# A change to a kernel

A Trainium2 kernel in raw Bass. Each change is traced through the code before it is run; then its result is given, and at the end why.

## The inputs

From the reference program:

~~~python
D_MODEL = 1024
BATCH = 1
SEQ = 1024
DEPTH = 1
CHUNK = 64
D_MIX = D_MODEL
D_A = D_MIX // 2
H_A = 4
C_A = D_A // H_A
MIX_BLOCK = 128
D_B = D_MIX - D_A
HEAD_DIM = 64
H_B = D_B // HEAD_DIM
KV_B = 2
GQA = H_B // KV_B
WINDOW = 128
WIN_CHUNKS = WINDOW // CHUNK
N_BUCKETS = 32
MAX_DISTANCE = 128
IN_WIDTH = 2 * D_A + D_B + 2 * KV_B * HEAD_DIM
D_FF = -(-8 * D_MODEL // (3 * 256)) * 256
EPS = 1e-6
NEG = -1e30
kernel_name = "hybrid_sgu_swa_sink_t5_trunk"
_drawn_inputs = setup_inputs
def setup_inputs(seed: int = 0) -> dict:
    key = jax.random.key(seed)
    ks = jax.random.split(key, 18)
    f32 = jnp.float32
    nrm = lambda k, shape, s: jax.random.normal(k, shape, f32) * s
    return {
        "x": nrm(ks[0], (BATCH, SEQ, D_MODEL), 1.0),
        "mix_norm_g": 1.0 + nrm(ks[1], (DEPTH, D_MODEL), 0.05),
        "w_in": nrm(ks[2], (DEPTH, D_MODEL, IN_WIDTH), D_MODEL ** -0.5),
        "sgu_ln_g": 1.0 + nrm(ks[3], (DEPTH, D_A), 0.05),
        "sgu_ln_b": nrm(ks[4], (DEPTH, D_A), 0.02),
        "sgu_w": nrm(ks[5], (DEPTH, H_A, MIX_BLOCK, MIX_BLOCK), MIX_BLOCK ** -0.5),
        "sgu_b": 1.0 + nrm(ks[6], (DEPTH, H_A, MIX_BLOCK), 0.1),
        "sinks": nrm(ks[7], (DEPTH, H_B), 0.5),
        "rel_bias": nrm(ks[8], (N_BUCKETS, H_B), 0.5),
        "group_norm_g": 1.0 + nrm(ks[9], (DEPTH, D_MIX), 0.05),
        "w_out": nrm(ks[10], (DEPTH, D_MIX, D_MODEL), D_MIX ** -0.5),
        "ffn_norm_g": 1.0 + nrm(ks[11], (DEPTH, D_MODEL), 0.05),
        "w_gate": nrm(ks[12], (DEPTH, D_MODEL, D_FF), D_MODEL ** -0.5),
        "w_up": nrm(ks[13], (DEPTH, D_MODEL, D_FF), D_MODEL ** -0.5),
        "w_down": nrm(ks[14], (DEPTH, D_FF, D_MODEL), D_FF ** -0.5),
        "final_norm_g": 1.0 + nrm(ks[15], (D_MODEL,), 0.05),
    }
def setup_inputs(seed=0):
    import zlib
    import numpy as np
    out = dict(_drawn_inputs(seed))
    spreads = {}
    factors = {'sgu_ln_g': 11.454, 'sgu_ln_b': 27.865, 'sinks': 46.696, 'sgu_b': 3.105}
    for name, (base, spread) in spreads.items():
        noise = np.random.default_rng([zlib.crc32(name.encode()), seed]).standard_normal(out[name].shape)
        drawn = base * np.exp(spread * noise) if base else spread * noise
        out[name] = __import__('jax').numpy.asarray(drawn.astype(out[name].dtype))
    for name, factor in factors.items():
        out[name] = (out[name] * factor).astype(out[name].dtype)
    return out
~~~

## The kernel

This version passes the check below. Parts that the changes do not touch are left out, as marked.

~~~python
import concourse.bass as bass
from concourse import mybir
from contextlib import ExitStack
def bucket_runs(chunk, window, n_buckets, max_distance):
    nb = n_buckets // 2
    exact = nb // 2
    assert max_distance == exact * 2 ** ((nb - exact) // 2)
    def bucket(rel):
        n = abs(rel)
        far = n if n < exact else min(exact + (n * n // (exact * exact)).bit_length() - 1, nb - 1)
        return (nb if rel > 0 else 0) + far
    runs = []
    for at, rel in enumerate(range(1 - window, chunk)):
# ... lines 14 to 18 left out
def hybrid_trunk_layer(nc, x, xT, mix_gT, w_in, sgu_ln_g, sgu_ln_b, sgu_w, sgu_b, sinks, rel_bias,
                       group_norm_g, w_out, ffn_norm_g, w_gate, w_up, w_down, final_norm_g, out):
    F32, F32R = mybir.dt.float32, mybir.dt.float32r
    ALU, ACT, AX = mybir.AluOpType, mybir.ActivationFunctionType, mybir.AxisListType
    P = 128
    ROWS, D = x.shape
    T = ROWS // P
    K = D // P
    DA = sgu_ln_g.shape[0]
    HA = sgu_w.shape[0]
    NBUCK, HB = rel_bias.shape
    DH = (D - DA) // HB
    KV = 2
    G = HB // KV
# ... lines 33 to 39 left out
    EPS, NEG = 1e-6, -1e30
# ... lines 41 to 43 left out
    assert T == 8 and K == 8 and HA == 4 and G == 4 and D == 2 * C and DA == C
    BASE = -(-(nc.sbuf_usable_end - nc.sbuf_bytes_remaining) // 64) * 64
    def at(name, kb, shape, dtype=F32):
        n = 4
        for s in shape[1:]:
            n *= s
        offset = BASE + int(kb * 1024)
        assert offset + n <= nc.sbuf_usable_end, name
        return nc.alloc_sbuf_tensor_at(name, shape, dtype, offset=offset)
# ... lines 53 to 57 left out
    v_sb = [at(f"v_sb{s}", 112 + 2 * s, [P, DA]) for s in range(4)]
# ... lines 59 to 64 left out
    vn = at("vn", 168, [P, T, DA])
    bsB = at("bsB", 188, [P, HA, P])
    sgu_raw = at("sgu_raw", 190, [P, HA, P])
    ya_raw = [at(f"ya_raw{s}", 186 + 2 * s, [P, C]) for s in range(2)]
    roots = [at("roots0", 184, [P, C]), at("roots1", 190, [P, C])]
    kT, vT = at("kT", 192, [P, CH + ROWS]), at("vT", 196.25, [P, CH + ROWS])
    ident = at("ident", 200.5, [P, P])
    small = at("small", 201, [P, 256])
    sgu_wT, Bc = at("sgu_wT", 202, [P, HA, P]), at("Bc", 204, [P, HA, P])
    NV = K + 2 * HA
    vecs, ones = at("vecs", 206, [NV, P]), at("ones", 206.5, [P, P])
    qT = [at("qT0", 168, [P, NCH // 2, G, CH]), at("qT1", 0, [P, NCH // 2, G, CH])]
    V2 = at("V2", 176, [P, NCH, KV, DH])
    bias = at("bias", 188, [P, KV, 2, WIN])
    S = at("S", 8, [P, KV, 2, 2, WIN])
# ... lines 80 to 85 stand in the diff
    woB_raw = [at(f"woB_raw{j}", 144 + 4 * j, [P, D]) for j in range(4)]
    xr = [at(f"xr{s}", a, [P, D]) for s, a in enumerate((160, 164, 26))]
    x2n = at("x2n", 196.25, [P, D])
    ffn_gB = at("ffn_gB", 202, [P, D])
    x2_sq_last = at("x2_sq_last", 16, [P, D])
    QT = HT
    B11 = at("B11", 128, [P, QT, 2, 4, P], F32R)
    B21 = at("B21", 144, [P, QT, 2, 4, P], F32R)
    T14_raw, T14_lo = at("T14_raw", 96, [P, QT, 2, 4, P]), at("T14_lo", 96, [P, QT, 2, 4, P], F32R)
    T23_raw, T23_lo = at("T23_raw", 112, [P, QT, 2, 4, P]), at("T23_lo", 112, [P, QT, 2, 4, P], F32R)
    B22_raw, B22_lo = at("B22_raw", 0, [P, QT, 4, P]), at("B22_lo", 0, [P, QT, 4, P], F32R)
    COMBO_RAW = {"T1": T14_raw[:, :, 0], "T4": T14_raw[:, :, 1], "T2": T23_raw[:, :, 0], "T3": T23_raw[:, :, 1], "B22": B22_raw[:]}
# ... lines 98 to 122 left out
    rb_hi = [at(f"rb_hi{n}", a + 6, [P, C], F32R) for n, a in enumerate(SLOTS_AT)]
    Y = at("Y", 32, [P, T, D])
    fin_g = at("fin_g", 168, [P, D])
    junk = at("junk", 172, [P, D])
    c0 = [0]
    def cols(n):
        c0[0] += n
        assert c0[0] <= 256
        return small[:, c0[0] - n:c0[0]]
    gains = cols(NV)
    grp_g, ln_g, ln_b = gains[:, 0:K], gains[:, K:K + HA], gains[:, K + HA:NV]
# ... lines 134 to 140 stand in the diff
    late = at("late", 207, [P, 64])
    ssq2, ms2, rstd2 = late[:, 0:T], late[:, T:2 * T], late[:, 2 * T:3 * T]
    ssq_f, ms_f, rstd_f = late[:, 3 * T:4 * T], late[:, 4 * T:5 * T], late[:, 5 * T:6 * T]
    ssq_h, ms_h = late[:, 6 * T:6 * T + HT], late[:, 6 * T + HT:7 * T]
    bias_dram = nc.dram_tensor("bias_by_offset", [CH, HB, KW], F32, kind="Internal")
    x2_dram = nc.dram_tensor("x2_rows", [T, P, D], F32, kind="Internal")
    a_dram = {n: nc.dram_tensor(f"act_{n}", [IT, P, C], F32, kind="Internal") for n in ("A11", "A12", "A22", "S1", "S2", "S3", "S4")}
    wT_dram = nc.dram_tensor("w_down_T", [IT, 4, P, C], F32, kind="Internal")
    xt = x.rearrange("(t p) d -> t p d", p=P)
    assert tuple(xT.shape) == (2, K, P, C) and tuple(mix_gT.shape) == (P, K)
    ot = out.rearrange("(t p) d -> t p d", p=P)
# ... lines 152 to 156 left out
    COL = {"k": 2 * DA + HB * DH, "v": 2 * DA + HB * DH + KV * DH}
# ... lines 158 to 160 left out
    UNITS += [(f"q{t}", h) for h in range(2) for t in range(G)]
# ... lines 162 to 201 left out
    with ExitStack() as ctx:
        ps = ctx.enter_context(nc.psum_tensor("ps", [P, 8, C], F32))
        def sem(name):
            return ctx.enter_context(nc.semaphore(name))
        ident_set, ident_ready, consts_ready, zero_ready = (sem(n) for n in ("ident_set", "ident_ready", "consts_ready", "zero_ready"))
        wv0_in, rel_in, setup_in, ffng_in, fin_in = (
            sem(n) for n in ("wv0_in", "rel_in", "setup_in", "ffng_in", "fin_in"))
        bias_out, bias_in, rel_built = sem("bias_out"), sem("bias_in"), sem("rel_built")
        setup_T, gains_ready, wT_copied, wT_ready, rowsum_done, Bc_ready, sinks_ready = (
            sem(n) for n in ("setup_T", "gains_ready", "wT_copied", "wT_ready", "rowsum_done", "Bc_ready", "sinks_ready"))
        x_in = [sem(f"x_in{s}") for s in range(4)]
        x_sq, x_mse, x_rstd, rstd_T, roots_ready, hT_hi_ready, hT_ready = (
            sem(n) for n in ("x_sq", "x_mse", "x_rstd", "rstd_T", "roots_ready", "hT_hi_ready", "hT_ready"))
        block_in = [sem(f"block_in{k}") for k in range(K)]
        LOADED = [16 if k == 0 else 32 for k in range(K)]
        wv_hi_ready, wv_split = sem("wv_hi_ready"), sem("wv_split")
        va_done, v_ready, v_bn, v_stats, v_mse, v_rstd, vn_ready = (
            sem(n) for n in ("va_done", "v_ready", "v_bn", "v_stats", "v_mse", "v_rstd", "vn_ready"))
        raw_in = [sem(f"raw_in{s}") for s in range(2)]
        item_hi, item_split, unit_done, unit_out = (sem(n) for n in ("item_hi", "item_split", "unit_done", "unit_out"))
        mix_done, ya_mixed, u_ready, ya_mul, ya_hi_ready, ya_ready, ya_T, ya_squared, ssqA_ready, msA_ready, rA_ready = (
            sem(n) for n in ("mix_done", "ya_mixed", "u_ready", "ya_mul", "ya_hi_ready", "ya_ready", "ya_T", "ya_squared",
                             "ssqA_ready", "msA_ready", "rA_ready"))
        vwin_T, vwin_ready = sem("vwin_T"), sem("vwin_ready")
# ... lines 226 to 233 stand in the diff
        x2_stored = [sem(f"x2_stored{s}") for s in range(3)]
        out_done, out_added, x2_sq, ms2_ready, rstd2_ready, x2n_ready, h2_T, h2_ready = (
            sem(n) for n in ("out_done", "out_added", "x2_sq", "ms2_ready", "rstd2_ready", "x2n_ready", "h2_T",
                             "h2_ready"))
        A11_in, A12_in, A2_in = ([sem(f"{n}_in{m}") for m in range(2)] for n in ("A11", "A12", "A2"))
        w_hi_ready, w_split, w_summed = sem("w_hi_ready"), sem("w_split"), sem("w_summed")
        T2_raw, T4_raw, combo_raw, combo_hi, combo_ready = (sem(n) for n in ("T2_raw", "T4_raw", "combo_raw", "combo_hi", "combo_ready"))
        prod_done, copied, c_summed, silu_done, a_ready, a_summed = (
            sem(n) for n in ("prod_done", "copied", "c_summed", "silu_done", "a_ready", "a_summed"))
        A11_out = [sem(f"A11_out{n}") for n in range(2)]
        A22_out, A12_S_out = sem("A22_out"), sem("A12_S_out")
        wd_in, wd_summed, wd_out = sem("wd_in"), sem("wd_summed"), sem("wd_out")
        step_in = [sem(f"step_in{n}") for n in range(NSLOT)]
        y_in, step_hi, step_split, step_done, prod_out, y_added = (
            sem(n) for n in ("y_in", "step_hi", "step_split", "step_done", "prod_out", "y_added"))
        half_sq, half_mse = sem("half_sq"), sem("half_mse")
        x2n_half = sem("x2n_half")
        ssq_ready, fin_mse, fin_rstd, fin_ready, stored = (sem(n) for n in ("ssq_ready", "fin_mse", "fin_rstd", "fin_ready", "stored"))
        block = ctx.enter_context(nc.Block())
        @block.sync
        def _(sp):
# ... lines 255 to 262 left out
            def item_load(n):
# ... lines 264 to 269 left out
                else:
                    col = COL[c] if c in COL else (0 if c[0] == "u" else 2 * DA) + int(c[1]) * P
                    if c[0] == "q":
                        src = [w_in_k[:, :, 2 * DA + g * G * DH + int(c[1]) * DH:2 * DA + g * G * DH + (int(c[1]) + 1) * DH] for g in range(KV)]
# ... lines 274 to 278 left out
            for k in range(K):
                sp.dma_start(wv_raw[k // 2][:, k % 2, :], w_in_k[:, k, DA:2 * DA]).then_inc(block_in[k] if k else wv0_in, 16)
# ... lines 281 to 283 left out
            sp.dma_start(vecs[0:HA, :], group_norm_g[0:DA].rearrange("(k p) -> k p", p=P)).then_inc(setup_in, 16)
            sp.dma_start(vecs[HA:K, :].rearrange("t (g d) -> t g d", g=KV),
                         group_norm_g[DA:D].rearrange("(g t d) -> t g d", g=KV, t=G)).then_inc(setup_in, 16)
# ... lines 287 to 318 left out
            for t in range(G):
                for g in range(KV):
                    row = DA + (g * G + t) * DH
# ... lines 322 to 343 left out
            for r in range(T):
# ... lines 345 to 354 left out
                if r == 5:
# ... lines 356 to 360 left out
                    sp.wait_ge(pv_done, T)
# ... lines 362 to 481 left out
        def _(pool):
            nc.gpsimd.memset(ident[:], 0.0).then_inc(ident_set, 1)
            nc.gpsimd.memset(minus_half, -0.5).then_inc(consts_ready, 1)
            pool.wait_ge(ident_set, 1)
            nc.gpsimd.affine_select(out=ident[:], in_=ident[:], compare_op=ALU.not_equal, fill=1.0, base=0,
                                    pattern=[[-1, P]], channel_multiplier=1).then_inc(ident_ready, 1)
            def root(src, ms, dst, n, mse, done, value):
                nc.gpsimd.tensor_scalar(ms, src, 1.0 / n, EPS, ALU.mult, ALU.add).then_inc(mse, 1)
                pool.wait_ge(mse, value)
                nc.gpsimd.tensor_tensor(dst, ms, minus_half[:, 0:dst.shape[1]], ALU.pow).then_inc(done, 1)
            def x_roots(h):
                cs = slice(HT * h, HT * h + HT)
                pool.wait_ge(x_sq, HT * h + HT)
                root(ssq_x[:, cs], ms_x[:, cs], rstd_x[:, cs], D, x_mse, x_rstd, h + 1)
            def v_root(r):
                pool.wait_ge(v_stats, r + 1)
                nc.gpsimd.tensor_scalar(ms_v[:, r:r + 1], mv_v[:, 2 * r + 1:2 * r + 2], EPS, None, ALU.add).then_inc(v_mse, 1)
                pool.wait_ge(v_mse, r + 1)
                nc.gpsimd.tensor_tensor(rstd_v[:, r:r + 1], ms_v[:, r:r + 1], minus_half[:, 0:1], ALU.pow).then_inc(v_rstd, 1)
            pool.wait_ge(consts_ready, 1)
            nc.gpsimd.memset(ones[:], 1.0).then_inc(zero_ready, 1)
# ... lines 503 to 518 left out
            root(ssqA, msA, rA, DA, msA_ready, rA_ready, 1)
            def w_sum(i, n, m):
                sub = nc.gpsimd.tensor_tensor
                if n == "S1":
# ... lines 523 to 525 left out
                    sub(w_r["P5", m][:], A21s[m][:], A22s[m][:], ALU.add).then_inc(w_summed, 1)
# ... lines 527 to 530 left out
                    else:
                        pool.wait_ge(A12_in[m], 32)
                    pool.wait_ge(w_summed, summed_at(i, "S1", m))
                    sub(w_r["P6", m][:], w_r["P5", m][:], (w_r["P1", m] if i else A11x[m])[:], ALU.subtract).then_inc(w_summed, 1)
                elif n == "S3":
                    if i:
                        pool.wait_ge(prod_done, done_at(i - 1, "P7", m))
                    sub(w_r["P7", m][:], (w_r["P1", m] if i else A11x[m])[:], A21s[m][:], ALU.subtract).then_inc(w_summed, 1)
                else:
                    pool.wait_ge(A12_in[m], 16 * (i + 2))
                    if i:
                        pool.wait_ge(prod_done, done_at(i - 1, "P3", m))
# ... lines 543 to 550 stand in the diff
                        w_sum(0, n, m)
# ... lines 552 to 557 stand in the diff
                n = 4 * q
                pool.wait_ge(wd_in, 32 * (q + 1))
                for d, x, y in ((1, 1, 0), (3, 3, 1), (2, 2, 3), (0, 3, 0)):
                    nc.gpsimd.tensor_tensor(wd[:, d, :], wd[:, x, :], wd[:, y, :], ALU.subtract).then_inc(wd_summed, 1)
                    n += 1
                    pool.wait_ge(wd_summed, n)
            def a_sums(i):
                pool.wait_ge(a_ready, 4 * i + 3)
                if i:
                    pool.wait_ge(A12_S_out, 80 * i)
                nc.gpsimd.tensor_tensor(Q1[:], U2[:], U5[:], ALU.add).then_inc(a_summed, 1)
                if i:
# ... lines 570 to 579 left out
            root(ssq2[:, T - 1:T], ms2[:, T - 1:T], rstd2[:, T - 1:T], D, ms2_ready, rstd2_ready, T)
# ... lines 581 to 596 left out
            for r in range(HT):
                pool.wait_ge(ssq_ready, r + 1)
                root(ssq_f[:, r:r + 1], ms_f[:, r:r + 1], rstd_f[:, r:r + 1], D, fin_mse, fin_rstd, r + 1)
            pool.wait_ge(half_sq, HT)
            nc.gpsimd.tensor_scalar(ms_h, ssq_h, 1.0 / D, EPS, ALU.mult, ALU.add).then_inc(half_mse, 1)
            pool.wait_ge(half_mse, 1)
            for r in range(HT, T):
                pool.wait_ge(ssq_ready, r + 1)
                nc.gpsimd.tensor_scalar(ms_f[:, r:r + 1], ssq_f[:, r:r + 1], 1.0 / D, ms_h[:, r - HT:r - HT + 1], ALU.mult, ALU.add).then_inc(fin_mse, 1)
                pool.wait_ge(fin_mse, r + 1)
                nc.gpsimd.tensor_tensor(rstd_f[:, r:r + 1], ms_f[:, r:r + 1], minus_half[:, 0:1], ALU.pow).then_inc(fin_rstd, 1)
        @block.tensor
        def _(pe):
            mm = nc.tensor.matmul
            def split_mm(dst, lhs, rhs, start, stop, onto=False):
                mm(dst, lhs[0], rhs[0], start=start, stop=False, skip_group_check=onto)
                mm(dst, lhs[0], rhs[1], start=False, stop=False, skip_group_check=onto)
                return mm(dst, lhs[1], rhs[0], start=False, stop=stop, skip_group_check=onto)
# ... lines 615 to 623 left out
            def roots_T(h):
                pe.wait_ge(x_rstd, h + 1)
                pe.wait_ge(v_ready, HT * h + 3 + h)
                for t in range(HT):
                    r = HT * h + t
                    last = nc.tensor.transpose(ps[:, ROOT_BANK[h], t * P:(t + 1) * P], rstd_x[:, r:r + 1].to_broadcast([P, P]), ident[:])
                last.then_inc(rstd_T, 1)
            pe.wait_ge(ident_ready, 1)
            for n in range(WARM):
                nc.tensor.transpose(ps[:, 0, 0:P], ident[:], ident[:])
            pe.wait_ge(hT_hi_ready, 1)
            pe.wait_ge(wv_hi_ready, 1)
            for t in range(HT):
                mm(ps[:, t, :], hT_hi[0][:, 0, t * P:(t + 1) * P], wv_hi[:, 0], start=True, stop=False)
            pe.wait_ge(wv_split, 1)
            for t in range(HT):
                mm(ps[:, t, :], hT_hi[0][:, 0, t * P:(t + 1) * P], wv_lo[:, 0], start=False, stop=False)
            pe.wait_ge(hT_ready, 1)
            for t in range(HT):
                mm(ps[:, t, :], hT_lo[0][:, 0, t * P:(t + 1) * P], wv_hi[:, 0], start=False, stop=False)
            for k in range(1, K):
                gate_block(0, k)
                if k == 5:
                    pe.wait_ge(setup_in, 112)
                    for h in range(HA):
                        last = nc.tensor.transpose(ps[:, 5, h * P:(h + 1) * P], sgu_raw[:, h, :], ident[:])
                    last.then_inc(setup_T, 1)
                    nc.tensor.transpose(ps[:, 4, 0:NV], vecs[:], ident[0:NV, 0:NV]).then_inc(setup_T, 1)
            pe.wait_ge(gains_ready, 1)
            pe.wait_ge(wT_copied, 1)
            for k in range(K):
                gate_block(1, k)
                if k == 4:
# ... lines 657 to 659 left out
                    mm(ps[:, 3, :], ones[:], sgu_wT[:].rearrange("q h p -> q (h p)"), start=True, stop=True).then_inc(rowsum_done, 1)
# ... lines 661 to 672 left out
            def spatial(m):
# ... lines 674 to 679 left out
                for t in range(HT):
                    last = mm(ps[:, MIX_BANK[m % 2], t * P:(t + 1) * P], vn[:, HT * half + t, h * P:(h + 1) * P], sgu_wT[:, h, :], start=True, stop=True)
                last.then_inc(mix_done, 1)
            def ya_rows(m):
# ... lines 684 to 686 left out
                for t in range(HT):
                    last = nc.tensor.transpose(ps[:, 4 + m % 2, t * P:(t + 1) * P], ya_raw[m % 2][:, t * P:(t + 1) * P], ident[:])
                last.then_inc(ya_T, 1)
            def value_windows(w):
# ... lines 691 to 694 left out
                for c in range(4):
                    a = (4 * w + c) * CH
                    last = nc.tensor.transpose(ps[:, 3 + w, c * P:(c + 1) * P], vT[:, a:a + WIN], ident[:])
# ... lines 698 to 716 left out
            def logits(r):
# ... lines 718 to 724 left out
                for ci in range(2):
                    c = 2 * r + ci
                    for tp in range(2):
                        for g in range(KV):
                            rows = slice(g * DH, (g + 1) * DH)
                            q = qT[r // HT][rows, c % (NCH // 2), 2 * tp:2 * tp + 2, :].rearrange("p t q -> p (t q)")
                            last = mm(ps[:, 3 + g, (2 * ci + tp) * P:(2 * ci + tp + 1) * P], q, kT[rows, c * CH:c * CH + WIN],
                                      start=True, stop=True)
                last.then_inc(logits_done, 1)
            def probs_T(r, ci):
                pe.wait_ge(pn_ready, r + 1)
                if ci == 1:
                    pe.wait_ge(pT_ready, 2 * r + 1)
                for g in range(KV):
                    for tp in range(2):
                        last = nc.tensor.transpose(ps[:, 5, (2 * g + tp) * P:(2 * g + tp + 1) * P], S[:, g, ci, tp, :], ident[:])
                last.then_inc(p_T, 1)
# ... lines 742 to 758 stand in the diff
            unit(NQ1 + 2)
            probs_T(0, 0)
            unit(NQ1 + 3)
            probs_T(0, 1)
            logits(1)
            values(0)
            def out_unit(r, n):
                u = out_at(r, n) - 1
                h = n % 2
                if u >= 3:
                    pe.wait_ge(out_added, u - 2)
                elif u < 2:
                    pe.wait_ge(unit_out, NU - 1 + u)
                if n < 2:
                    lhs = [ya[:, r, hl] for hl in range(2)]
                    rhs = (woA_hi, woA_lo)
                else:
                    pe.wait_ge(yb_ready, r + 1)
                    lhs = [yb[r % 2][:, hl] for hl in range(2)]
                    rhs = (woB_hi, woB_lo)
                cs = slice(h * C, (h + 1) * C)
                for k in range(4):
                    if n == 2 and r == 0:
                        pe.wait_ge(woB_split, k + 1)
                    last = split_mm(ps[:, u % 3, :], (lhs[0][:, k, :], lhs[1][:, k, :]), (rhs[0][:, k, cs], rhs[1][:, k, cs]), k == 0, k == 3)
                last.then_inc(out_done, 1)
            def h2_transposed(r, kh):
                if r == T - 1 and kh == 0:
                    pe.wait_ge(x2n_half, 1)
                else:
                    pe.wait_ge(x2n_ready, r + 1)
                if r == T - 2 and kh:
                    pe.wait_ge(out_added, out_at(T - 2, 3))
                elif r == T - 1:
                    pe.wait_ge(out_added, out_at(T - 1, 2 + kh))
                elif r or kh:
                    pe.wait_ge(h2_ready, 2 * r + kh)
                for k in range(4):
                    a = (4 * kh + k) * P
# ... lines 798 to 815 stand in the diff
                    if 0 < r < T - 2:
                        h2_transposed(r - 1, 0)
                    out_unit(r + 1, 1)
                    if r == T - 2:
                        h2_transposed(r - 1, 0)
                    values(r + 1)
                    if 0 < r < T - 2:
                        h2_transposed(r - 1, 1)
# ... lines 824 to 832 stand in the diff
                    if p in ("P1", "P2"):
                        pe.wait_ge(h2_ready, 2 * HT)
                    else:
                        pe.wait_ge(combo_ready, HT + ("P6", "P5", "P7", "P3", "P4").index(p))
                if p == "P1":
                    if i >= 2 and m == 0:
                        pe.wait_ge(silu_done, 4 * (i - 2) + 4)
                    if i >= 2 and m == 1:
                        pe.wait_ge(a_ready, 4 * (i - 2) + 4)
                    if i == 0 and m == 0:
                        pe.wait_ge(s_added, 2 * T + 1)
                    if i == 1:
                        pe.wait_ge(h2_ready, 2 * T)
                elif p == "P2":
                    if i:
                        pe.wait_ge(c_summed, 6 * (i - 1) + 1 + m)
# ... lines 849 to 855 stand in the diff
                    if i:
                        pe.wait_ge(c_summed, 6 * (i - 1) + 5 + m)
                    else:
                        pe.wait_ge(h2_ready, 2 * T)
                elif p == "P7":
                    pe.wait_ge(copied, 6 * i + 3 + m)
                elif p == "P3":
                    pe.wait_ge(copied, 6 * i + 5 + m)
                else:
                    pe.wait_ge(c_summed, 6 * i + 3 + m)
                dst = ps[:, bank(i, p, m), :].rearrange("p (t n) -> p t n", n=P)
# ... lines 867 to 907 left out
        def _(act_e):
            actv = nc.scalar.activation
            def square(r):
                act_e.wait_ge(x_in[r % 4], 16 * (r // 4 + 1))
                actv(xs[r % 4][:], xs[r % 4][:], ACT.Square, accum_out=ssq_x[:, r:r + 1]).then_inc(x_sq, 1)
            def xT_block(h, k):
                act_e.wait_ge(block_in[k], LOADED[k] + 16 * h)
                actv(hT_hi[h][:, k, :], hT_raw[h][:, k, :], ACT.Copy).then_inc(hT_hi_ready, 1)
            def wv_block(k):
# ... lines 917 to 920 left out
                actv(wv_hi[:, k, :], wv_raw[k // 2][:, k % 2, :], ACT.Copy, scale=mix_g[:, k:k + 1]).then_inc(wv_hi_ready, 1)
            def gated_rows(r):
# ... lines 923 to 926 left out
                actv(v_sb[r % 4][:], ps[:, r, :], ACT.Gelu_apprx_tanh, scale=rstd_x[:, r:r + 1]).then_inc(v_ready, 1)
            ARRIVED = [0, 0]
            def item(c):
# ... lines 930 to 932 left out
                if c[0] == "A":
# ... lines 934 to 937 left out
                    actv(woA_hi[:, m, :], raw[n % 2][:], ACT.Copy, scale=grp_g[:, m:m + 1]).then_inc(item_hi, 1)
                else:
# ... lines 940 to 943 left out
                    for k in range(K):
                        last = actv(w_hi[SLOT[c]][:, k, :], raw[n % 2][:, k * P:(k + 1) * P], ACT.Copy, scale=mix_g[:, k:k + 1])
# ... lines 946 to 966 left out
            def roots_copy(h):
# ... lines 968 to 970 left out
                actv(roots[h][:], ps[:, ROOT_BANK[h], :], ACT.Copy).then_inc(roots_ready, 1)
# ... lines 972 to 975 left out
            def u_gelu(m):
                act_e.wait_ge(unit_out, NU0 + m + 1)
                u = ps[:, (NU0 + m) % 2, :]
                actv(u, u, ACT.Gelu_apprx_tanh).then_inc(u_ready, 1)
            def ya_hi_rows(m):
# ... lines 981 to 984 left out
                actv(ya[:, HT * half:HT * half + HT, 0, h, :], ya_raw[m % 2][:].rearrange("p (t n) -> p t n", n=P), ACT.Copy).then_inc(ya_hi_ready, 1)
            def ya_square(m):
                h, half = m // 2, m % 2
                act_e.wait_ge(ya_T, m + 1)
                for t in range(HT):
                    part, r = ps[:, 4 + m % 2, t * P:(t + 1) * P], HT * half + t
                    last = actv(part, part, ACT.Square, accum_out=ssq_ya[:, h * T + r:h * T + r + 1])
# ... lines 992 to 1004 left out
            def probabilities(r):
                act_e.wait_ge(negm_ready, r + 1)
                for g in range(KV):
                    for ci in range(2):
                        for tp in range(2):
                            n = 4 * g + 2 * ci + tp
                            last = actv(S[:, g, ci, tp, :], S[:, g, ci, tp, :], ACT.Exp, bias=neg_m[:, n:n + 1], accum_out=den[:, n:n + 1])
                    if g == 0:
                        yield
                last.then_inc(p_ready, 1)
                act_e.wait_ge(sinkd_ready, r + 1)
                actv(sink_e, sink_d, ACT.Exp).then_inc(sinke_ready, 1)
                yield
            def probs_to_sbuf(r, ci):
                act_e.wait_ge(p_T, 2 * r + ci + 1)
                if r:
                    act_e.wait_ge(pv_done, r)
                actv(pT[:, ci, :], ps[:, 5, :], ACT.Copy).then_inc(pT_ready, 1)
# ... lines 1023 to 1029 stand in the diff
                act_e.wait_ge(ybraw_ready, r + 1)
                if r >= 2:
# ... lines 1032 to 1039 stand in the diff
                    act_e.wait_ge(unit_done, NU)
                actv(woB_hi[:, t, :], woB_raw[t][:], ACT.Copy, scale=grp_g[:, HA + t:HA + t + 1]).then_inc(woB_hi_ready, 1)
            def x2_square(r):
                act_e.wait_ge(out_added, out_at(r, 3))
                if r and r < T - 1:
                    act_e.wait_ge(h2_T, 2 * r)
                actv((x2n if r < T - 1 else x2_sq_last)[:], xr[r % 3][:], ACT.Square, accum_out=ssq2[:, r:r + 1]).then_inc(x2_sq, 1)
            def h2_split(r, kh):
                flat = "p k n -> p (k n)"
                act_e.wait_ge(h2_T, 2 * r + kh + 1)
                src = ps[:, H2_BANK[r, kh], :]
                if r < HT:
                    actv((B11, B21)[kh][:, r, 0].rearrange(flat), src, ACT.Copy)
                    actv(T14_raw[:, r, kh].rearrange(flat), src, ACT.Copy).then_inc(combo_raw, 1)
                else:
                    dst = B22_raw[:, r - HT] if kh else T23_raw[:, r - HT, 1]
                    actv(dst.rearrange(flat), src, ACT.Copy).then_inc(combo_raw, 1)
            def T2_hi(t):
                act_e.wait_ge(T2_raw, t + 1)
                if t == 0:
                    act_e.wait_ge(pv_done, T)
                    act_e.wait_ge(p_T, 2 * T)
                actv(COMBO_HI["T2"][:, t].rearrange("p k n -> p (k n)"), T23_raw[:, t, 0].rearrange("p k n -> p (k n)"), ACT.Copy).then_inc(combo_hi, 1)
            def combo_to_hi(n):
                act_e.wait_ge(out_done, 4 * T)
                act_e.wait_ge(h2_ready, 2 * T - 2 if n == "T1" else 2 * T)
                actv(COMBO_HI[n].rearrange("p t k n -> p t (k n)"), COMBO_RAW[n].rearrange("p t k n -> p t (k n)"), ACT.Copy).then_inc(combo_hi, 1)
            def weight_hi(i, p, m):
# ... lines 1068 to 1082 left out
                actv(w_h[p, m][:], src[:], ACT.Copy).then_inc(w_hi_ready, 1)
# ... lines 1084 to 1127 left out
            def copy_product(i, n):
                p, m = (("P1", 0), ("P1", 1), ("P6", 0), ("P6", 1), ("P5", 0), ("P5", 1))[n]
                act_e.wait_ge(prod_done, done_at(i, p, m))
                if i == 0 and n == 0:
                    act_e.wait_ge(out_done, 4 * T)
                if n == 0:
                    dst = G1
                    if i:
                        act_e.wait_ge(a_ready, 4 * i - 3)
                elif n == 1:
                    dst = U1[i % 2]
                    if i >= 2:
# ... lines 1140 to 1146 stand in the diff
                        act_e.wait_ge(a_ready, 4 * i - 1)
                elif n == 3:
                    dst = U2
                    if i:
                        act_e.wait_ge(A12_S_out, 80 * i)
                elif n == 4:
                    dst = G5
                    if i:
                        act_e.wait_ge(a_ready, 4 * i)
                else:
                    dst = U5
# ... lines 1158 to 1162 left out
                actv(dst[:], ps[:, bank(i, p, m), :], ACT.Copy).then_inc(copied, 1)
            def gate_silu(i, n):
                if n < 3:
                    g = (G1, G5, G2)[n]
                    act_e.wait_ge(c_summed, 6 * i + 2 * n + 1)
                    actv(g[:], g[:], ACT.Silu).then_inc(silu_done, 1)
                else:
                    act_e.wait_ge(prod_done, done_at(i, "P4", 0))
                    act_e.wait_ge(a_ready, 4 * i + 2)
                    actv(G5[:], ps[:, bank(i, "P4", 0), :], ACT.Silu).then_inc(silu_done, 1)
            def step_to_hi(s):
                n = s % NSLOT
                act_e.wait_ge(step_in[n], 32 * (s // NSLOT + 1))
                actv(ra_hi[n][:], ra[n][:], ACT.Copy).then_inc(step_hi, 1)
                actv(rb_hi[n][:], rb[n][:], ACT.Copy).then_inc(step_hi, 1)
# ... lines 1178 to 1235 left out
            def row_square(r):
                if r < HT:
# ... lines 1238 to 1241 left out
                    actv(junk[:], Y[:, r, :], ACT.Square, accum_out=ssq_f[:, r:r + 1]).then_inc(ssq_ready, 1)
                else:
                    act_e.wait_ge(y_added, HT * (len(PR) - 1) + r - HT + 1)
                    act_e.wait_ge(ssq_ready, r)
                    actv(junk[:, 0:C], Y[:, r, 0:C], ACT.Square, accum_out=ssq_f[:, r:r + 1]).then_inc(ssq_ready, 1)
            for s in range(4, NSTEP):
                step_to_hi(s)
            for r in range(HT, T):
# ... lines 1250 to 1255 left out
                actv(junk[:, C:D], Y[:, r, C:D], ACT.Square, accum_out=ssq_h[:, r - HT:r - HT + 1]).then_inc(half_sq, 1)
# ... lines 1257 to 1259 left out
        def _(dve):
            tt, ts, stt = nc.vector.tensor_tensor, nc.vector.tensor_scalar, nc.vector.scalar_tensor_tensor
# ... lines 1262 to 1265 left out
            def wv_block(k):
                dve.wait_ge(wv_hi_ready, k + 1)
                stt(wv_lo[:, k, :], wv_raw[k // 2][:, k % 2, :], mix_g[:, k:k + 1], wv_hi[:, k, :].bitcast(F32), ALU.mult, ALU.subtract).then_inc(wv_split, 1)
# ... lines 1269 to 1275 left out
            def v_centre(r):
                dve.wait_ge(v_rstd, r + 1)
                ts(vn[:, r, :], v_sb[r % 4][:], mv_v[:, 2 * r:2 * r + 1], rstd_v[:, r:r + 1], ALU.subtract, ALU.mult).then_inc(vn_ready, 1)
            def item(c):
                n = ITEMS.index(c)
                dve.wait_ge(item_hi, n + 1)
                if c[0] == "A":
                    m = int(c[1])
                    stt(woA_lo[:, m, :], raw[n % 2][:], grp_g[:, m:m + 1], woA_hi[:, m, :].bitcast(F32), ALU.mult, ALU.subtract).then_inc(item_split, 1)
                else:
                    s = SLOT[c]
                    for k in range(K):
                        last = stt(w_lo[s][:, k, :], raw[n % 2][:, k * P:(k + 1) * P], mix_g[:, k:k + 1], w_hi[s][:, k, :].bitcast(F32), ALU.mult, ALU.subtract)
# ... lines 1289 to 1295 left out
            def offsets():
# ... lines 1297 to 1299 left out
                for h in range(HA):
                    last = stt(Bc[:, h, :], ps[:, 3, h * P:(h + 1) * P], ln_b[:, h:h + 1], bsB[:, h, :], ALU.mult, ALU.add)
                last.then_inc(Bc_ready, 1)
                for ci in range(2):
                    for t2 in range(2):
                        rows = slice(t2 * CH, (t2 + 1) * CH)
                        last = ts(neg_sink[rows].rearrange("p (g c a) -> p g c a", g=KV, c=2)[:, :, ci, :],
                                  sinks_rep[rows].rearrange("p (g a b) -> p g a b", g=KV, a=2)[:, :, :, t2], -1.0, None, ALU.mult)
# ... lines 1308 to 1330 left out
            def evict(j):
# ... lines 1332 to 1334 left out
                src, root = ps[:, j % 2, :], roots[half][:]
                rows = slice(CH + half * C, CH + (half + 1) * C)
                if c == "k":
                    if half == 0:
                        dve.wait_ge(zero_ready, 3)
                    last = tt(kT[:, rows], src, root, ALU.mult)
                elif c == "v":
                    last = tt(vT[:, rows], src, root, ALU.mult)
                elif c[0] == "u":
                    last = tt(src, src, root, ALU.mult)
                else:
                    chunks = "p (c q) -> p c q"
                    last = stt(qT[half][:, :, int(c[1]), :], src.rearrange(chunks, q=CH), SCALE, root.rearrange(chunks, q=CH), ALU.mult, ALU.mult)
                last.then_inc(unit_out, 1)
            def ya_mix(m):
# ... lines 1350 to 1356 left out
                stt(ya_raw[m % 2][:].rearrange("p (t n) -> p t n", n=P), ps[:, MIX_BANK[m % 2], :].rearrange("p (t n) -> p t n", n=P), ln_g[:, h:h + 1],
                    Bc[:, h, :].unsqueeze(1).to_broadcast([P, HT, P]), ALU.mult, ALU.add).then_inc(ya_mixed, 1)
            def ya_gate(m):
                dve.wait_ge(ya_mixed, m + 1)
                dve.wait_ge(u_ready, m + 1)
                tt(ya_raw[m % 2][:], ya_raw[m % 2][:], ps[:, (NU0 + m) % 2, :], ALU.mult).then_inc(ya_mul, 1)
# ... lines 1363 to 1389 left out
            nc.vector.tensor_reduce(ssqA, ssq_ya.rearrange("p (h t) -> p t h", h=HA), AX.X, ALU.add).then_inc(ssqA_ready, 1)
# ... lines 1391 to 1396 left out
            def add_bias(r):
# ... lines 1398 to 1400 left out
                else:
                    dve.wait_ge(p_T, 2 * r)
                dve.wait_ge(logits_done, r + 1)
                for g in range(KV):
                    last = tt(S[:, g].rearrange("p c a j -> p c (a j)"), ps[:, 3 + g, :].rearrange("p (c n) -> p c n", c=2),
                              bias[:, g].rearrange("p a j -> p (a j)").unsqueeze(1).to_broadcast([P, 2, 2 * WIN]), ALU.add)
# ... lines 1407 to 1413 left out
            def maxima(r):
                nc.vector.tensor_reduce(smax, S[:].rearrange("p g c a j -> p (g c a) j"), AX.X, ALU.max).then_inc(s_max, 1)
                dve.wait_ge(s_max, r + 1)
                stt(neg_m, smax, -1.0, neg_sink, ALU.mult, ALU.min).then_inc(negm_ready, 1)
                dve.wait_ge(negm_ready, r + 1)
                tt(sink_d, neg_m, neg_sink, ALU.subtract).then_inc(sinkd_ready, 1)
            def normal_probs(r):
                dve.wait_ge(p_ready, r + 1)
                dve.wait_ge(sinke_ready, r + 1)
                tt(den_all, den, sink_e, ALU.add).then_inc(den_ready, 1)
                dve.wait_ge(den_ready, r + 1)
                nc.vector.reciprocal(rden, den_all).then_inc(rden_ready, 1)
                dve.wait_ge(rden_ready, r + 1)
                flat = S[:].rearrange("p g c a j -> p (g c a) j")
                tt(flat, flat, rden.unsqueeze(2).to_broadcast([P, HB, WIN]), ALU.mult).then_inc(pn_ready, 1)
# ... lines 1429 to 1434 stand in the diff
            def add_out(r, n):
                u, h = out_at(r, n) - 1, n % 2
                cs = slice(h * C, (h + 1) * C)
                dve.wait_ge(out_done, u + 1)
                if n == 0:
                    dve.wait_ge(xr_in[r % 3], 16 * (r // 3 + 1))
                    if r == 0:
                        dve.wait_ge(rA_ready, 1)
                if n == 2:
                    dve.wait_ge(rB_ready, r + 1)
                    dve.wait_ge(out_added, out_at(r, 1))
                scale = (rA if n < 2 else rB)[:, r:r + 1]
                stt(xr[r % 3][:, cs], ps[:, u % 3, :], scale, xr[r % 3][:, cs], ALU.mult, ALU.add).then_inc(out_added, 1)
            def norm_x2(r):
# ... lines 1449 to 1453 left out
                if r == T - 1:
                    stt(x2n[:, 0:C], xr[r % 3][:, 0:C], rstd2[:, r:r + 1], ffn_gB[:, 0:C], ALU.mult, ALU.mult).then_inc(x2n_half, 1)
                    stt(x2n[:, C:D], xr[r % 3][:, C:D], rstd2[:, r:r + 1], ffn_gB[:, C:D], ALU.mult, ALU.mult).then_inc(x2n_ready, 1)
                    return
                stt(x2n[:], xr[r % 3][:], rstd2[:, r:r + 1], ffn_gB[:], ALU.mult, ALU.mult).then_inc(x2n_ready, 1)
# ... lines 1459 to 1500 left out
                    dve.wait_ge(w_summed, summed_at(i, "S4", m))
                src = A22s[m] if p == "P4" else w_r[p, m]
                tt(w_l[p, m][:], src[:], w_h[p, m][:].bitcast(F32), ALU.subtract).then_inc(w_split, 1)
            add_bias(0)
            maxima(0)
            evict(NQ1 + 1)
            normal_probs(0)
            evict(NQ1 + 2)
            evict(NQ1 + 3)
            add_bias(1)
            maxima(1)
# ... lines 1512 to 1517 stand in the diff
            woB_piece(1)
            for r in range(T):
                if r:
                    norm_x2(r - 1)
                if r and r + 1 < T:
                    add_out(r + 1, 0)
                if r + 2 < T:
                    add_bias(r + 2)
                    maxima(r + 2)
                if r == 0:
                    woB_piece(2)
                    woB_piece(3)
# ... lines 1530 to 1543 stand in the diff
                if r == T - 3:
                    weight_lo(0, "P1", 0)
                    weight_lo(0, "P1", 1)
            weight_lo(0, "P2", 0)
            weight_lo(0, "P6", 0)
            norm_x2(T - 1)
            h2_lo(T - 2, 0)
            h2_lo(T - 2, 1)
            weight_lo(0, "P2", 1)
            def sum_product(i, n):
                g, m = n // 2, n % 2
                dst = ((G1, U1[i % 2]), (G5, U5), (G2, U2))[g][m]
# ... lines 1556 to 1558 left out
                tt(dst[:], ps[:, bank(i, p, m), :], dst[:], ALU.add).then_inc(c_summed, 1)
            def gate(i, n):
                dve.wait_ge(silu_done, 4 * i + n + 1)
                if n < 3:
                    u = (U1[i % 2], U5, U2)[n]
                    dve.wait_ge(c_summed, 6 * i + 2 * n + 2)
                    tt(u[:], (G1, G5, G2)[n][:], u[:], ALU.mult).then_inc(a_ready, 1)
                else:
# ... lines 1567 to 1572 left out
                    tt(U4[:], ps[:, bank(i, "P4", 1), :], G5[:], ALU.mult).then_inc(a_ready, 1)
# ... lines 1574 to 1640 left out
            def add_product(q, n):
# ... lines 1642 to 1654 left out
                tt(Y[:, r0 + n, cs], ps[:, DOWN_BANK[p][n], :], Y[:, r0 + n, cs], ALU.add).then_inc(y_added, 1)
            def final(r):
                dve.wait_ge(fin_rstd, r + 1)
                for cs in STORES[r]:
                    stt(Y[:, r, cs], Y[:, r, cs], rstd_f[:, r:r + 1], fin_g[:, cs], ALU.mult, ALU.mult).then_inc(fin_ready, 1)
# ... lines 1660 to 1696 left out
~~~

## The check

Each version is built for the chip and then run in the instruction-level simulator with its race detector on. The run must end, and the outputs must be finite and agree with the reference within bounds. A version can fail by a data race, a semaphore race, a deadlock, NaN or inf, wrong values, a read of memory that it has not written, or a refusal by the build. The simulator fills memory that was never written with NaN and refuses most reads of bytes that still belong to an earlier tile.

## Change 1, to the kernel above

~~~diff
--- before.py
+++ after.py
@@ -80,6 +80,7 @@
     pT = at("pT", 12, [P, 2, C])
     yb = [at(f"yb{s}", 16 + 4 * s, [P, 2, G, P], F32R) for s in range(2)]
     yb_raw = at("yb_raw", 24, [P, G, P])
+    yb_sq = at("yb_sq", 206, [P, P])
     ya = at("ya", 96, [P, T, 2, HA, P], F32R)
     woA_hi, woA_lo = at("woA_hi", 64, [P, HA, D], F32R), at("woA_lo", 80, [P, HA, D], F32R)
     woB_hi, woB_lo = at("woB_hi", 32, [P, G, D], F32R), at("woB_lo", 48, [P, G, D], F32R)
@@ -134,7 +135,7 @@
     ssq_x, ms_x, rstd_x = cols(T), cols(T), cols(T)
     st_v, mv_v, ms_v, rstd_v = cols(6), cols(2 * T), cols(T), cols(T)
     ssq_ya, ssqA, msA, rA = cols(HA * T), cols(T), cols(T), cols(T)
-    ssqB, msB, rB = cols(T), cols(T), cols(T)
+    msB, rB = cols(T), cols(T)
     sinks_rep, neg_sink = cols(HB), cols(HB)
     smax, neg_m, sink_d, den, sink_e, den_all, rden = (cols(HB) for _ in range(7))
     minus_half, mix_g = cols(T), cols(K)
@@ -226,8 +227,8 @@
         logits_done, s_added, s_max, negm_ready, sinkd_ready, p_ready, sinke_ready, den_ready, rden_ready, pn_ready = (
             sem(n) for n in ("logits_done", "s_added", "s_max", "negm_ready", "sinkd_ready", "p_ready", "sinke_ready",
                              "den_ready", "rden_ready", "pn_ready"))
-        p_T, pT_ready, pv_done, ybraw_ready, yb_hi_ready, yb_ready, yb_T, yb_squared, msB_ready, rB_ready = (
-            sem(n) for n in ("p_T", "pT_ready", "pv_done", "ybraw_ready", "yb_hi_ready", "yb_ready", "yb_T", "yb_squared",
+        p_T, pT_ready, pv_done, ybraw_ready, yb_hi_ready, yb_ready, yb_squared, yb_summed, yb_total, msB_ready, rB_ready = (
+            sem(n) for n in ("p_T", "pT_ready", "pv_done", "ybraw_ready", "yb_hi_ready", "yb_ready", "yb_squared", "yb_summed", "yb_total",
                              "msB_ready", "rB_ready"))
         woB_hi_ready, woB_split = sem("woB_hi_ready"), sem("woB_split")
         xr_in = [sem(f"xr_in{s}") for s in range(3)]
@@ -543,8 +544,6 @@
                     pool.wait_ge(w_summed, summed_at(i, "S2", m))
                     sub(w_r["P3", m][:], w_r["P2", m][:], w_r["P6", m][:], ALU.subtract).then_inc(w_summed, 1)
             for r in range(T):
-                pool.wait_ge(yb_squared, r + 1)
-                root(ssqB[:, r:r + 1], msB[:, r:r + 1], rB[:, r:r + 1], DA, msB_ready, rB_ready, r + 1)
                 if r == T - 1:
                     pool.wait_ge(out_done, out_at(T - 1, 1))
                     for n, m in SUMS[0][:2]:
@@ -552,6 +551,8 @@
                 if r >= 1:
                     pool.wait_ge(x2_sq, r)
                     root(ssq2[:, r - 1:r], ms2[:, r - 1:r], rstd2[:, r - 1:r], D, ms2_ready, rstd2_ready, r)
+                pool.wait_ge(msB_ready, r + 1)
+                nc.gpsimd.tensor_tensor(rB[:, r:r + 1], msB[:, r:r + 1], minus_half[:, 0:1], ALU.pow).then_inc(rB_ready, 1)
             for n, m in SUMS[0][2:5]:
                 w_sum(0, n, m)
             def wd_sums(q):
@@ -742,17 +743,15 @@
             def values(r):
                 pe.wait_ge(pT_ready, 2 * r + 2)
                 if r:
-                    pe.wait_ge(yb_squared, r)
+                    pe.wait_ge(msB_ready, r)
                 for ci in range(2):
                     for g in range(KV):
                         last = mm(ps[g * DH:(g + 1) * DH, 6, ci * G * CH:(ci + 1) * G * CH], V2[:, 2 * r + ci, g, :], pT[:, ci, g * G * CH:(g + 1) * G * CH],
                                   start=True, stop=True)
                 last.then_inc(pv_done, 1)
-            def yb_rows(r):
-                pe.wait_ge(ybraw_ready, r + 1)
-                for t in range(G):
-                    last = nc.tensor.transpose(ps[:, 6, t * P:(t + 1) * P], yb_raw[:, t, :], ident[:])
-                last.then_inc(yb_T, 1)
+            def yb_totals(r):
+                pe.wait_ge(yb_summed, r + 1)
+                mm(ps[:, 6, 0:1], yb_sq[:], ones[:, 0:1], start=True, stop=True).then_inc(yb_total, 1)
             unit(NQ1)
             logits(0)
             unit(NQ1 + 1)
@@ -798,18 +797,18 @@
                     last = nc.tensor.transpose(ps[:, H2_BANK[r, kh], k * P:(k + 1) * P], x2n[:, a:a + P], ident[:])
                 last.then_inc(h2_T, 1)
             out_unit(0, 0)
-            yb_rows(0)
             out_unit(0, 1)
             out_unit(1, 0)
             probs_T(1, 0)
+            yb_totals(0)
             logits(2)
             probs_T(1, 1)
             for r in range(T):
                 if 0 < r < T - 1:
-                    yb_rows(r)
                     probs_T(r + 1, 0)
                     out_unit(r + 1, 0)
                     probs_T(r + 1, 1)
+                    yb_totals(r)
                 if 0 < r < T - 2:
                     logits(r + 2)
                 if r + 1 < T:
@@ -824,9 +823,9 @@
                 out_unit(r, 2)
                 if r == T - 2:
                     h2_transposed(r - 1, 1)
+                out_unit(r, 3)
                 if r == T - 2:
-                    yb_rows(r + 1)
-                out_unit(r, 3)
+                    yb_totals(r + 1)
             def product(i, p, m):
                 pe.wait_ge(w_split, split_at(i, p, m))
                 if i == 0:
@@ -849,7 +848,7 @@
                     elif m == 0:
                         pe.wait_ge(pT_ready, 2 * T)
                     else:
-                        pe.wait_ge(yb_squared, T)
+                        pe.wait_ge(msB_ready, T)
                 elif p == "P6":
                     pe.wait_ge(copied, 6 * i + 1 + m)
                 elif p == "P5":
@@ -1023,7 +1022,6 @@
             def yb_to_sbuf(r):
                 act_e.wait_ge(pv_done, r + 1)
                 if r:
-                    act_e.wait_ge(yb_T, r)
                     act_e.wait_ge(yb_ready, r)
                 actv(yb_raw[:].rearrange("p t (c q) -> p t c q", c=2), ps[:, 6, :].rearrange("p (c t q) -> p t c q", c=2, t=G),
                      ACT.Copy).then_inc(ybraw_ready, 1)
@@ -1032,8 +1030,7 @@
                     act_e.wait_ge(out_done, out_at(r - 2, 3))
                 actv(yb[r % 2][:, 0], yb_raw[:], ACT.Copy).then_inc(yb_hi_ready, 1)
             def yb_square(r):
-                act_e.wait_ge(yb_T, r + 1)
-                actv(ps[:, 6, :], ps[:, 6, :], ACT.Square, accum_out=ssqB[:, r:r + 1]).then_inc(yb_squared, 1)
+                actv(ps[:, 6, :], ps[:, 6, :], ACT.Square).then_inc(yb_squared, 1)
             def woB_piece(t):
                 act_e.wait_ge(block_in[t], LOADED[t] + 48)
                 if t == 0:
@@ -1140,7 +1137,7 @@
                         act_e.wait_ge(A11_out[i % 2], 16 * (i // 2))
                         act_e.wait_ge(a_summed, 4 * (i - 2) + 3)
                     if i == 1:
-                        act_e.wait_ge(yb_T, T)
+                        act_e.wait_ge(yb_ready, T)
                 elif n == 2:
                     dst = G2
                     if i:
@@ -1429,6 +1426,15 @@
             def yb_lo(r):
                 dve.wait_ge(yb_hi_ready, r + 1)
                 tt(yb[r % 2][:, 1], yb_raw[:], yb[r % 2][:, 0].bitcast(F32), ALU.subtract).then_inc(yb_ready, 1)
+            def yb_sum(r):
+                dve.wait_ge(yb_squared, r + 1)
+                if r:
+                    dve.wait_ge(yb_total, r)
+                tensor = ps[:, 6, :].rearrange("p (c t q) -> p c q t", c=2, t=G)
+                nc.vector.tensor_reduce(yb_sq[:].rearrange("p (c q) -> p c q", c=2), tensor, AX.X, ALU.add).then_inc(yb_summed, 1)
+            def yb_mean(r):
+                dve.wait_ge(yb_total, r + 1)
+                ts(msB[:, r:r + 1], ps[:, 6, 0:1], 1.0 / DA, EPS, ALU.mult, ALU.add).then_inc(msB_ready, 1)
             def woB_piece(t):
                 dve.wait_ge(woB_hi_ready, t + 1)
                 stt(woB_lo[:, t, :], woB_raw[t][:], grp_g[:, HA + t:HA + t + 1], woB_hi[:, t, :].bitcast(F32), ALU.mult, ALU.subtract).then_inc(woB_split, 1)
@@ -1512,6 +1518,7 @@
             yb_lo(0)
             add_out(0, 0)
             normal_probs(1)
+            yb_sum(0)
             add_out(0, 1)
             add_out(1, 0)
             woB_piece(0)
@@ -1530,14 +1537,19 @@
                 if r + 1 < T:
                     if r:
                         h2_lo(r - 1, 0)
+                    yb_mean(r)
                     add_out(r + 1, 1)
                     yb_lo(r + 1)
+                else:
+                    yb_mean(r)
                 add_out(r, 2)
                 if r + 2 < T:
                     normal_probs(r + 2)
                 if r and r + 1 < T:
                     h2_lo(r - 1, 1)
                 add_out(r, 3)
+                if r + 1 < T:
+                    yb_sum(r + 1)
                 if r == T - 2:
                     T2_to_lo(0)
                     T2_to_lo(1)
~~~

### Trace

1. Hunks in order.
 - `yb_sq` is added at 206 KiB, `[P, P]` fp32, 512 bytes.
 - `ssqB` leaves `small`, so 8 columns fewer are used.
 - Semaphore `yb_T` goes; `yb_summed` and `yb_total` come.
 - Pool: the `yb_squared` wait and the `ssqB` root go. A single `pow` from `msB` to `rB` is placed after the `ssq2` root.
 - PE: `values` waits `msB_ready`. `yb_rows` (four transposes into bank 6) becomes `yb_totals` (one matmul into `ps[:, 6, 0:1]`), called later.
 - PE: P2 with m = 1 waits `msB_ready` T.
 - ACT: `yb_to_sbuf` and `yb_square` lose their `yb_T` waits, and the square loses `accum_out`. The i == 1 copy waits `yb_ready` T.
 - DVE: `yb_sum` and `yb_mean` are added, with calls before and inside the row loop.

2. Space and owners at 206. `vecs` is `[NV, P]` with NV = 8 + 8 = 16, so it holds bytes 206 to 206.5 KiB on partitions 0 to 15. `ones` starts at 206.5 and `late` at 207. `Bc` and `ffn_gB` end at 206. Thus `yb_sq` overlays only `vecs` among the printed buffers.
 Can `vecs` still be read? Its printed reader is the PE transpose after `pe.wait_ge(setup_in, 112)`. `yb_sum(0)` waits `yb_squared` 1, which follows `pv_done` 1 on a later PE matmul. MATMULs complete in program order by the Trainium skill's TensorE page, so that transpose and the loads it waited for are finished.
 Buffers on lines 98 to 122 are unseen.

3. Is the new sum the same quantity? `values` writes partitions `g*DH + d` and columns `(c t q)` of bank 6. The square is elementwise. `"p (c t q) -> p c q t"` reduced over X leaves, for each (g, d) partition, 128 columns (c q), each summed over t = 4. `mm(ps[:, 6, 0:1], yb_sq[:], ones[:, 0:1])` computes `yb_sq.T @ ones`, so output partition (c q) holds a sum over 128 × 4 = 512 = DA values. That row order matches `yb_raw`'s `(c q)`. `yb_mean` then gives sum/DA + EPS, and the Pool raises it to -0.5. The mathematics is unchanged.

4. Operand legality. The stationary operand is `[128,128]` fp32 in SBUF, the moving one `[128,1]` fp32, and the output is one PSUM column. `tensor_reduce` has one PSUM input and writes SBUF. `ts` reads PSUM and writes `msB`. Pool touches only `msB`, `rB` and `minus_half`, all in `small`. `ones` was set by the Pool memset and already read by the row-sum matmul, with no printed later writer. `start=True` clears bits over bank 6, but neither `values` matmuls nor this one carries an open group across it. All are legal.

5. Bank 6 accesses for one r:
 - PE `values(r)` ends with `pv_done` r+1.
 - ACT `yb_to_sbuf(r)` waits `pv_done` r+1 and reads.
 - ACT `yb_square(r)` reads and writes in place with no wait of its own.
 - DVE `yb_sum(r)` waits `yb_squared` r+1.
 - PE `yb_totals(r)` waits `yb_summed` r+1 and overwrites column 0.
 - DVE `yb_mean(r)` waits `yb_total` r+1.
 - PE `values(r+1)` waits `msB_ready` r+1.
 Could the bare square run before `yb_to_sbuf(r)` reads? The ACT call list is left out, but in the old code the square waited `yb_T` r+1, which needed `ybraw_ready` r+1 from that copy. The call must therefore follow the copy, and ACT's own `act_e.wait_ge(ybraw_ready, r + 1)` inside `yb_to_sbuf`, behind the copy, orders the two. The square's input is covered by the copy's `pv_done` wait. Two engines never share the bank unordered.

6. `yb_sq` reuse: `yb_sum(r)` waits `yb_total` r before overwriting what `yb_totals(r-1)` read. `yb_raw` reuse: its readers are now ACT's hi copy and DVE's `yb_lo`. `act_e.wait_ge(yb_ready, r)` covers `yb_lo(r-1)`, which itself waited the hi copy. The i == 1 copy into `U1` waits `yb_ready` T, covering the last reads. P2 m = 1 waits `msB_ready` 8, the last bank 6 read.

7. Deadlock, start. PE: `out_unit(0,0)`, `(0,1)`, `(1,0)` with u = 0, 1, 2, so none waits `out_added`; then `probs_T(1,0)` waits `pn_ready` 2. DVE has `normal_probs(1)` after `add_out(0,0)`, before `yb_sum(0)`. `yb_totals(0)` then needs `yb_squared` 1. Does ACT reach `yb_square(0)` without needing PE's `logits(2)` or `probs_T(1,1)`, which follow? If its call stands after `probs_to_sbuf(1, 1)`, PE blocks. The deciding ACT order is left out, so this stays open.

8. Deadlock, middle trip r = 3. PE: `probs_T(4,0)`, `out_unit(4,0)`, `probs_T(4,1)`, `yb_totals(3)`, `logits(5)`. `yb_sum(3)` is at the end of DVE trip 2, after `normal_probs(4)` and `add_out(2,3)`, all supplied earlier by PE.
 Can ACT hold `yb_square(3)` behind `probabilities(5)`, which needs `logits(5)`? In the old code Pool trip 3 waited `yb_squared` 4 before giving `rstd2_ready` 3, and DVE's `norm_x2(2)` precedes `add_bias(5)`. A square placed after `probabilities(5)` would have hung the passing kernel. The same chain places it before `h2_split(2, 0)`. `probs_to_sbuf(4,1)` may precede it harmlessly, since `probs_T(4,1)` comes before `yb_totals(3)`. No cycle there.

9. Last trips. PE r = 6: `values(7)`, `out_unit(6,2)`, `h2_transposed(5,1)`, `out_unit(6,3)`, `yb_totals(7)`. DVE trip 6 has `add_out(6,3)`, then `yb_sum(7)` waiting `yb_squared` 8 and `yb_total` 7; the latter came from `yb_totals(6)` early in PE trip 6. DVE trip 7: `norm_x2(6)`, then `yb_mean(7)` in the `else`. Counts: `yb_summed`, `yb_total` and `msB_ready` each reach 8, calls for r = 0..7 once each (`yb_sum` and `yb_totals`: 0 before the loop, 1 to 6 inside, 7 at r = T-2; `yb_mean(r)`: in trip r).

10. Pool order. Trip r now waits `x2_sq` r first, then `msB_ready` r+1. `x2_sq` r needs `add_out(r-1,3)`, already before DVE trip r, and `rB_ready` r+1 is needed only by `add_out(r,2)` later in trip r. At r = 7, `w_sum` precedes `rB`. Could its inputs depend on `rB` 8? The old `rstd2_ready` 7 also came after these sums and gates `norm_x2(6)`, which precedes `add_out(7,2)`; so they do not. `pow` reads `msB` after the DVE completion semaphore, so no added Pool-to-Pool read remains.

11. Weighing. Values, layout, bank 6 ordering and reuse of `yb_raw` and `yb_sq` all close. The open item is the ACT position of `yb_square(0)` against `probs_to_sbuf(1, 1)`; an unseen overlay at 206 KiB is a smaller one. The riskiest new access is the column write in `yb_totals` over bank 6, closed by `pe.wait_ge(yb_summed, r + 1)` and followed by `pe.wait_ge(msB_ready, r)` in `values`. The forecast is a pass, with a hang at the first rows as the main alternative.

Verdict before the run: it passes the check (chance of passing: 81 in 100).

### Result

The version passed the check.

## Why change 1 passed

A near version deadlocked:

~~~text
DeadlockException: Deadlock detected!
simulate(): machine quiescent with 24 timeline(s) still parked — deadlock:
  Core 0: PE waits for DVE, DVE waits for ACT, ACT waits for PE.
  Core 0: PE is stuck at I-3428 (Matmult, kernel.py:749): msB_ready (Sem185) is 6 and must be >= 7. DVE I-8857 (TensorScalarPtr, kernel.py:1437) would add 1, but comes 1 instruction after I-8855, where DVE is stuck; 1 more instruction would add to it.
  Core 0: DVE is stuck at I-8855 (TensorTensor, kernel.py:1428): yb_hi_ready (Sem180) is 7 and must be >= 8. ACT I-7225 (Activation, kernel.py:1031) would add 1, but comes 3 instructions after I-7221, where ACT is stuck.
[cut]
~~~

From that version to this one:

~~~diff
--- before.py
+++ after.py
@@ -1538,9 +1538,8 @@
                     if r:
                         h2_lo(r - 1, 0)
-                    if r + 2 < T or r == 0:
-                        yb_mean(r)
+                    yb_mean(r)
                     add_out(r + 1, 1)
                     yb_lo(r + 1)
-                if r + 2 >= T and r:
+                else:
                     yb_mean(r)
                 add_out(r, 2)
~~~

The easiest place to break is DVE trip r = 6. There `yb_mean(r)` stands before `yb_lo(r + 1)`.

PE's `values(7)` waits `msB_ready` 7, which only `yb_mean(6)` gives. ACT's `yb_to_sbuf(7)` and its hi copy need `pv_done` 8 from `values(7)`. `yb_lo(7)` needs `yb_hi_ready` 8 from that copy. So `yb_mean(6)` must be issued ahead of `yb_lo(7)` on the same in-order queue.

The near version guarded the early call with `if r + 2 < T or r == 0:`, false at r = 6 since 8 < 8 fails. Its call under `if r + 2 >= T and r:` then came after `yb_lo(7)`. The message matches: `msB_ready` 6 must be >= 7 on PE. DVE is stuck at I-8855 on `yb_hi_ready` 7, must be >= 8, with I-8857 behind it. ACT waits for PE.

With the unconditional call and the `else`, trip 6 gives `msB_ready` 7 first, and `yb_mean(7)` in trip 7 has no `yb_lo` ahead of it in that trip. The rule comes from the code's waits, and the message shows the cycle.

On a chip. No chip run of this version is shown, and a pass in the simulator leaves that open.

The trace in hindsight. The forecast was right. What decided it was steps 3, 5 and 6: the sum, the bank 6 order and the reuse of `yb_raw`. Step 5 names the `msB_ready` r+1 wait of `values(r+1)`. Steps 8 and 9 never set `yb_mean(6)` against `yb_lo(7)`, the order that the near version broke, so the main deadlock risk was not closed. Step 7 left the ACT place of `yb_square(0)` open on left-out lines, and step 2 left open an unseen overlay at 206 KiB; the pass settles both for the simulator only.

To carry over. When a reduction's result becomes the release that the next matmul into the same bank waits for, check for every trip, the last two included, that its producer is issued before any instruction on its own queue that needs that matmul's output.
